# Attention layer with windowed, dilated and latent heads, gating and normalization

A Trainium2 kernel in Tile, and a series of changes to it. Each change is traced through the code, then its result is given.

The first phase projects the input with TensorE matmuls on high and low F32R halves into PSUM `mm` tiles, and spills queries, keys, values and gates to DRAM scratch. Guard work interleaved with the gate projections finds a per-query maximum, stored negated in `nmd`. For each of four head pairs `attend` then sums a mask product, X cross terms and Y terms with ALiBi rows and `nmd` in an `s` bank; ScalarE writes the exponential to an `e` tile, and `pv` multiplies it with values into `o` while elementwise adds build the row sums in `acc`. `attend3` treats the latent heads, `divide` normalizes, and a last projection with layer normalization writes the output. `Order` and `InOrder` chain the instructions of an engine, `chain` holds pv work behind the scoring, and the scheduler adds semaphores and slot waits.

## The inputs

The reference program's inputs, by name, type and shape:

~~~text
x: float32 [1, 2048, 1024]
w_in: float32 [1024, 2976]
q_norm_g: float32 [256]
w_uq: float32 [256, 768]
kv_norm_g: float32 [128]
w_ukv: float32 [128, 1024]
w_o: float32 [1024, 1024]
ln_g: float32 [1024]
ln_b: float32 [1024]
~~~

## The kernel

This version passes the check below. Parts that the changes do not touch are left out, as marked.

~~~python
from collections import deque
from contextlib import ExitStack
import numpy as np
import concourse.bass as bass
import concourse.tile as tile
from concourse import mybir
F32 = mybir.dt.float32
F32R = mybir.dt.float32r
BF16 = mybir.dt.bfloat16
AF = mybir.ActivationFunctionType
ALU = mybir.AluOpType
AX = mybir.AxisListType
PSUM = bass.MemoryType.PSUM
DRAM = bass.MemoryType.DRAM
P = 128
S = 2048
D = 1024
KT = D // P
NC = 4
CH = S // NC
NB = S // P
HEADS = 8
PAIRS = HEADS // 2
NEG = -1.0e30
LN_EPS = 1e-5
RMS_EPS = 1e-6
HOLD = 12
UQE = 20
SCB = 4
GFIRST = 4
GPAUSE = 6
LEAD = 42
TA = 0.22
TB = 0.28
TC = 0.22
TD = 0.25
K1T = (4, 6, 8)
WOT = (16, 18.5, 21, 26.5, 25.5, 28)
MARG = 2.5
MXT = 3
SPL = 8
XSB = 2
W1 = 1
LT = (1, 2, 3, 4, 5, 6, 7, 14, 13, 20, 26)
KT3 = (1, 2, 13, 14, 15, 16)
T2 = 0.4
G2 = 1
AD = lambda kb, h: kb % 3 == 1
PV = 0
EPD = 1
EPL = 0
WP = 0
WL = 2
OB = 2
LEAD4 = 98
ALPHA = 2.0 ** 0.25
SCALE_B = 96.0 ** -0.5
INV_FREQ = [
    "0x1.0000000000000p+0", "0x1.1feb340000000p-1", "0x1.43d1360000000p-2", "0x1.6c310e0000000p-3",
    "0x1.99999a0000000p-4", "0x1.ccab860000000p-5", "0x1.030dc40000000p-5", "0x1.235a720000000p-6",
    "0x1.47ae140000000p-7", "0x1.7089380000000p-8", "0x1.9e7c6e0000000p-9", "0x1.d22a500000000p-10",
    "0x1.0624de0000000p-10", "0x1.26d42c0000000p-11", "0x1.4b96be0000000p-12", "0x1.74eea60000000p-13",
]
MT = {"cq": (0, 1), "ckv": (2,), "ak": (3, 4, 5, 6), "aq": (7, 8, 9, 10), "ag": (11, 12, 13, 14), "bg": (15, 16, 17, 18)}
NMT = 19
def f32(ap):
    return ap.bitcast(F32)
def dma(eng, out, in_):
    out, in_ = (f32(t) if t.dtype == F32R else t for t in (out, in_))
    eng.dma_start(out=out, in_=in_)
def strip(ap):
    return ap.rearrange("p (r i) -> p i r", r=16)
def flat(ap):
    return ap
def nat(ap):
    return ap.rearrange("p (i r) -> p i r", r=16)
def n1(t, n, m=1):
    return t[:, n * P : (n + m) * P]
def n2(t, c, v, m=1):
    return t[:, c * CH : (c + m) * CH].rearrange("p (j v) -> p v j", v=4)[:, v]
def n3(t, r):
    return t.rearrange("p (j r) -> p r j", r=16)[:, r]
def s1(t, n, m=1):
    c, b = n // 4, n % 4
    return t[:, c * CH : (c + 1) * CH].rearrange("p (r b i) -> p b r i", r=16, b=4)[:, b : b + m]
def s2(t, c, v, m=1):
    return t.rearrange("p (c u v i) -> p v c u i", c=4, u=4, v=4)[:, v, c : c + m]
def s3(t, r):
    return t.rearrange("p (c r i) -> p r c i", c=4, r=16)[:, r]
class Order:
    def __init__(self, tc):
        self.tc = tc
        self.prev = None
        self.side = deque()
        self.every = 1.0
        self.debt = 0.0
    def _pin(self, ins):
        if self.prev is not None:
            self.tc.add_manual_dep(
# ... lines 100 to 102 left out
    def matmul(self, out, lhsT, rhs, start, stop):
        self._pin(self.tc.nc.tensor.matmul(out, lhsT, rhs, start=start, stop=stop))
    def transpose(self, out, in_, ident):
        self._pin(self.tc.nc.tensor.transpose(out, in_, ident))
    def plan(self, work, span):
        self.flush()
        self.side = deque(work)
        self.every = span / max(1, len(work))
        self.debt = 0.0
    def tick(self, units=1.0):
        self.debt += units
        while self.side and self.debt >= self.every:
            self.debt -= self.every
            self.side.popleft()()
    def flush(self):
        while self.side:
            self.side.popleft()()
class InOrder:
    def __init__(self, tc, engine):
        self.tc, self.engine, self.prev = tc, engine, None
    def __getattr__(self, name):
        def call(*args, **kwargs):
            ins = getattr(self.engine, name)(*args, **kwargs)
            if self.prev is not None:
                self.tc.add_manual_dep(
# ... lines 128 to 132 left out
def body(ctx, tc, a, out):
    nc = tc.nc
    pe, act = Order(tc), InOrder(tc, nc.scalar)
    dram = ctx.enter_context(tc.tile_pool(name="dram", bufs=1, space=DRAM))
    def scratch(name, shape):
        return dram.tile(shape, F32, name=name)
    aqn, aqh, aql = (scratch(n, [512, S]) for n in ("aqn", "aqh", "aql"))
    akh, akl = scratch("akh", [512, S]), scratch("akl", [512, S])
    cnh, cnl = scratch("cnh", [384, S]), scratch("cnl", [384, S])
    ali = scratch("ali", [HEADS, 5, S])
    av = scratch("av", [S, 512])
    gat = scratch("gat", [D, S])
    qnh, qnl = scratch("qnh", [512, S]), scratch("qnl", [512, S])
    qrh, qrl = scratch("qrh", [256, S]), scratch("qrl", [256, S])
    knh, knl = scratch("knh", [512, S]), scratch("knl", [512, S])
    ssq, rms = scratch("ssq", [2, S]), scratch("rms", [2, S])
    krh, krl = scratch("krh", [32, S]), scratch("krl", [32, S])
    bv = scratch("bv", [S, 512])
    mixd = scratch("mixd", [D, S])
    mdr = scratch("mdr", [PAIRS, 3, 2, S])
    nmd = scratch("nmd", [PAIRS, 2, S])
    sums = scratch("sums", [2 * PAIRS * NC, 2, CH])
    const = ctx.enter_context(tc.tile_pool(name="const", bufs=1))
    ident = const.tile([P, P], F32, name="ident")
    dma(nc.scalar, out=ident, in_=a["ident"])
    identb = const.tile([P, P], BF16, name="identb")
    nc.vector.tensor_copy(identb, ident)
    ones = const.tile([P, 64], F32, name="ones")
    nc.vector.memset(ones, 1.0)
    msk = const.tile([P, 3, 512], BF16, name="msk")
    mxb = const.tile([P, 512], BF16, name="mxb")
    bigp = ctx.enter_context(tc.tile_pool(name="bigp", bufs=1))
    def big(shape, dt, name):
        return bigp.tile(shape, dt, tag="big", name=name, bufs=16)
    def three(o, lh, ll, rh, rl, n):
        seq = [(lh, rh), (ll, rh), (lh, rl)]
        for k in range(n):
# ... lines 170 to 172 left out
    def run(gen):
        for _ in gen:
            pe.tick()
    def drain(gen):
        for _ in gen:
            pass
    def load_pair(p, sync=nc.sync, room=None):
        d = {}
        cols = slice(p * P, (p + 1) * P)
        def rows(h):
            return slice((2 * p + h) * 64, (2 * p + h) * 64 + 64)
        def kx(h):
            t = d["KX", h] = big([P, S], F32R, "KX")
            dma(sync, out=t[0:64, :], in_=akh[rows(h), :])
            dma(sync, out=t[64:128, :], in_=akl[rows(h), :])
        def qx(h):
            t = d["QX", h] = big([P, S], F32R, "QX")
            dma(sync, out=t[0:64, :], in_=aql[rows(h), :])
            dma(sync, out=t[64:128, :], in_=aqh[rows(h), :])
        def ky(h):
            t = d["KY", h] = big([67, S], F32R, "KY")
            dma(sync, out=t[0:64, :], in_=akh[rows(h), :])
            dma(sync, out=t[64:67, :], in_=ali[2 * p + h, 0:3, :])
        def qy(h):
            t = d["QY", h] = big([67, S], F32R, "QY")
            dma(sync, out=t[0:64, :], in_=aqh[rows(h), :])
            dma(sync, out=t[64:66, :], in_=ali[2 * p + h, 3:5, :])
            dma(sync, out=t[66:67, :], in_=nmd[p, h : h + 1, :])
        def vb():
            t = d["vb"] = room() if room else big([P, NB, P], F32, "vb")
            for c in range(4):
                dma(sync, out=t[:, 4 * c : 4 * c + 4, :],
                    in_=av.rearrange("(c j v) d -> c j v d", c=4, v=4)[c, :, :, cols])
        def vc():
            t = d["vc"] = big([P, NB, P], F32, "vc")
            dma(sync, out=t, in_=av.rearrange("(j r) d -> j r d", r=16)[:, :, cols])
        def va():
            t = d["va"] = room()
            dma(sync, out=t, in_=av.rearrange("(n p) d -> p n d", p=P)[:, :, cols])
        return d, [lambda h=h, f=f: f(h) for h in range(2) for f in (kx, qx, ky, qy)] + [vb, vc, va]
    with ExitStack() as p1:
        wp = p1.enter_context(tc.tile_pool(name="wp", bufs=2))
        ps = p1.enter_context(tc.tile_pool(name="ps", bufs=1, space=PSUM))
# ... lines 216 to 218 left out
        def room_x(c):
            xt.append([[big([P, 4, CH], F32R, f"x{w}{c}{g}") for g in range(2)] for w in "hl"])
        for c in range(NC - 1):
            room_x(c)
        def xh(c, k):
            return xt[c][0][k // 4][:, k % 4, :]
        def xl(c, k):
            return xt[c][1][k // 4][:, k % 4, :]
        def mm():
            return ps.tile([P, CH], F32, tag="mm", name="mm", bufs=6)
        def load_w(j, pool=None, tags=("wh", "wl"), parts=1):
            pool = pool or wp
            h = pool.tile([P, KT, P], F32R, tag=tags[0], name="wh")
            l = pool.tile([P, KT, P], F32R, tag=tags[1], name="wl")
            n = KT // parts
            for i in range(parts):
                ks = slice(i * n, (i + 1) * n)
                t = wp.tile([P, KT, P], F32, tag="ws", name="ws")
# ... lines 237 to 240 left out
        def m_tile(w, c):
            o = mm()
            run(three(o, lambda k: w[0][:, k, :], lambda k: w[1][:, k, :],
                      lambda k: xh(c, k), lambda k: xl(c, k), KT))
            return o
        def spill(st, o, hi_d, lo_d, rows, cols, scale=1.0):
            h = st.tile([P, CH], F32R, tag="hi", name="hi")
            l = st.tile([P, CH], F32R, tag="lo", name="lo")
# ... lines 249 to 252 left out
        def spill_times(st, o, r, hi_d, lo_d, rows, cols):
            t = st.tile([P, CH], F32, tag="sc", name="sc", bufs=SCB)
            nc.vector.tensor_mul(t, o, r)
            spill(st, t, hi_d, lo_d, rows, cols)
        def spill_q(st, o, rows, cols):
            h = st.tile([P, CH], F32R, tag="hi", name="hi")
            l = st.tile([P, CH], F32R, tag="lo", name="lo")
            hs = st.tile([P, CH], F32R, tag="sc", name="hs", bufs=SCB)
# ... lines 261 to 266 left out
        def keys(st, i, w):
            for c in range(NC):
                spill(st, m_tile(w, c), akh, akl, slice(i * P, (i + 1) * P), slice(c * CH, (c + 1) * CH))
        with ExitStack() as p1a:
            sm = p1a.enter_context(tc.tile_pool(name="sm", bufs=1))
            st = p1a.enter_context(tc.tile_pool(name="sta", bufs=3))
            def load_x(c):
                st = {}
                def load(k):
                    st[k] = (xraw[k // 4][:, k % 4 : k % 4 + 2, :] if c == 0 else
                             sm.tile([P, 2, CH], F32, tag="xs", name="xs", bufs=XSB))
                    n = 1 if (c, k) == (0, 0) else 2
                    for i in range(0, 2, n):
                        dma(nc.sync, out=st[k][:, i : i + n, :], in_=a["xs"][c][:, k + i : k + i + n, :])
                def split(k):
                    t = st[k - k % 2][:, k % 2, :]
                    act.copy(xh(c, k), t)
                    eng = nc.vector if c == 0 or k == 7 or (c == 1 and k % 2) else nc.gpsimd
                    eng.tensor_sub(xl(c, k), t, f32(xh(c, k)))
                return ([lambda k=k: load(k) for k in range(0, KT, 2)], [lambda k=k: split(k) for k in range(KT)])
            gain = sm.tile([P, 3], F32, name="gain")
            dma(act, out=gain, in_=a["gain"])
            w3 = [(sm.tile([P, KT, P], F32R, name=f"w{j}h"), sm.tile([P, KT, P], F32R, name=f"w{j}l")) for j in range(2)]
            w3.append((wp.tile([P, KT, P], F32R, tag="wh", name="wh"), wp.tile([P, KT, P], F32R, tag="wl", name="wl")))
            def load_w3(j, k):
                dma(nc.sync, out=wraw[j // 2][:, j % 2, k : k + 2], in_=a["wi"][j][:, k : k + 2])
            def split_w3(j, k):
                h, l = (t[:, k : k + 2] for t in w3[j])
                t = wraw[j // 2][:, j % 2, k : k + 2]
                act.copy(h, t)
                nc.gpsimd.tensor_sub(l, t, f32(h))
# ... lines 298 to 311 left out
            onq = sm.tile([P, 1], F32, name="onq")
            nc.vector.memset(onq, 1.0)
            late = deque()
            for c in range(NC):
# ... lines 316 to 329 left out
                for j in range(3):
                    o = m_tile(w3[j], c) if c else o3[j]
                    q = sm.tile([P, CH], F32, tag="sq", name="sq", bufs=4)
# ... lines 333 to 336 left out
                    if j != 1:
                        v = ps.tile([1, CH], F32, tag="nm", name="nm", bufs=2)
                    def square_sum(j=j, cols=cols, v=v, q=q):
                        pe.matmul(v, onq, q, start=(j != 1), stop=(j != 0))
                        if j:
                            t = sm.tile([1, CH], F32, tag="ssq", name="ssq")
# ... lines 343 to 349 left out
        krp = krs_.enter_context(tc.tile_pool(name="krp", bufs=1))
        kr = krp.tile([P, NB, 32], F32, name="kr")
        rkv = krp.tile([P, NB], F32, name="rkv")
        def inverse_roots():
            v = krp.tile([P, 2, NB], F32, name="msq")
# ... lines 355 to 358 left out
            r = krp.tile([P, 2, NB], F32, name="rrt")
# ... lines 360 to 367 left out
        with ExitStack() as p1v:
            vp = p1v.enter_context(tc.tile_pool(name="vp", bufs=1))
            st = p1v.enter_context(tc.tile_pool(name="stv", bufs=1))
            wvs = []
            for hf in range(2):
                wv = [vp.tile([P, KT, 272], F32R, name=f"{t}{hf}") for t in ("vh", "vl")]
                for k in range(0, KT, 2):
                    t = wp.tile([P, KT * P], F32, tag="ws", name="wu")
# ... lines 376 to 382 left out
            for hf in range(2):
# ... lines 384 to 386 left out
                for n in range(NB):
# ... lines 388 to 393 left out
                    v = st.tile([P, CH], F32, tag="v", name="v", bufs=2)
# ... lines 395 to 398 left out
        def load_up(pool, name, cols):
            h = pool.tile([P, cols], F32R, name=name + "h")
            l = pool.tile([P, cols], F32R, name=name + "l")
            for s in range(0, cols, 512):
                t = wp.tile([P, KT * P], F32, tag="ws", name="wu")
                dma(nc.sync, out=t[:, 0:512], in_=a[name][:, s : s + 512])
                nc.scalar.copy(h[:, s : s + 512], t[:, 0:512])
                nc.gpsimd.tensor_sub(l[:, s : s + 512], t[:, 0:512], f32(h[:, s : s + 512]))
            return h, l
        def load_cn(pool, j, c, bufs):
            cols = slice(c * CH, (c + 1) * CH)
            h = pool.tile([P, CH], F32R, tag=f"ch{j}", name="ch", bufs=bufs)
            dma(nc.sync, out=h, in_=cnh[j * P : (j + 1) * P, cols])
            l = pool.tile([P, CH], F32R, tag=f"cl{j}", name="cl", bufs=bufs)
            dma(nc.sync, out=l, in_=cnl[j * P : (j + 1) * P, cols])
            return h, l
        with ExitStack() as p1k:
            up = p1k.enter_context(tc.tile_pool(name="upk", bufs=1))
            st = p1k.enter_context(tc.tile_pool(name="stk", bufs=3))
            for h in range(4):
                cols = slice(h * CH, (h + 1) * CH)
                af = st.tile([5 * HEADS, CH], F32, tag="v", name="af", bufs=2)
                dma(nc.sync, out=af, in_=a["ali"][:, cols])
                ar = st.tile([5 * HEADS, CH], F32R, tag="hi", name="ar")
                nc.scalar.copy(ar, af)
                dma(nc.sync, out=ali.rearrange("h r s -> (h r) s")[:, cols], in_=ar)
            wukv = load_up(up, "wukv", 1024)
            cosk = up.tile([P, NB, 32], F32, name="cosk")
            dma(nc.scalar, out=cosk, in_=a["cosk"])
            sink = up.tile([P, NB, 32], F32, name="sink")
            dma(nc.scalar, out=sink, in_=a["sink"])
            krs = st.tile([P, NB, 32], F32, tag="sc", name="krs", bufs=SCB)
            nc.gpsimd.tensor_mul(krs[:, :, 0:16], kr[:, :, 16:32], sink[:, :, 0:16])
            nc.gpsimd.tensor_mul(krs[:, :, 16:32], kr[:, :, 0:16], sink[:, :, 16:32])
            nc.gpsimd.tensor_mul(kr, kr, cosk)
            nc.gpsimd.tensor_add(kr, kr, krs)
            third = load_w(MT["ak"][2])
            keys(st, 1, second)
            def ukv(c):
                cols = slice(c * CH, (c + 1) * CH)
                ck = []
                def load():
                    ck.append(load_cn(up, 2, c, 2))
                    r = up.tile([P, CH], F32, tag="rk", name="rk", bufs=2)
                    dma(nc.sync, out=r, in_=rms[1, cols].partition_broadcast(P))
                    ck.append(r)
# ... lines 445 to 450 left out
                def up_v(b):
# ... lines 452 to 456 left out
                    v = st.tile([P, CH], F32, tag="v", name="v", bufs=2)
# ... lines 458 to 463 left out
                def rot():
# ... lines 465 to 467 left out
                    h = st.tile([P, CH], F32R, tag="hi", name="kh")[0:32, :]
                    l = st.tile([P, CH], F32R, tag="lo", name="kl")[0:32, :]
# ... lines 470 to 486 left out
        with ExitStack() as p1q:
            up = p1q.enter_context(tc.tile_pool(name="upq", bufs=1))
            st = p1q.enter_context(tc.tile_pool(name="stq", bufs=2))
            wuq = load_up(up, "wuq", 1536)
            def uq(c):
                cols = slice(c * CH, (c + 1) * CH)
                pre, rot = [], {}
                def load():
                    pre.extend([load_cn(up, 0, c, 2), load_cn(up, 1, c, 2)])
                    for n in ("cosq", "sinq"):
                        t = up.tile([P, CH], F32, tag=n, name=n)
                        dma(nc.sync, out=t, in_=a[n][:, cols])
                        pre.append(t)
                def up_q(m):
# ... lines 501 to 508 left out
                    t = st.tile([P, CH], F32, tag="sc", name="rr", bufs=SCB)
                    nc.vector.tensor_mul(t, o, r)
                    s = st.tile([P, CH], F32, tag="sc", name="rsh", bufs=SCB)
# ... lines 512 to 516 left out
                def spill_rot(m):
                    spill(st, rot[m], qrh, qrl, slice((m - 4) * P, (m - 3) * P), cols)
                def load_r():
                    r = up.tile([P, CH], F32, tag="rq", name="rq")
                    dma(nc.sync, out=r, in_=rms[0, cols].partition_broadcast(P))
                    pre.append(r)
# ... lines 523 to 540 left out
        with ExitStack() as p1g:
            gp = p1g.enter_context(tc.tile_pool(name="gp", bufs=1))
            bias = gp.tile([P, 12, 256], F32, name="bias")
            perm = gp.tile([P, 2, P], F32, name="perm")
            def pause():
                pass
            def guard(p):
                todo, tiles = [], []
                def load():
                    kh = gp.tile([P, S], F32R, tag="kh", name="kh")
                    qh = gp.tile([P, S], F32R, tag="qh", name="qh")
# ... lines 552 to 557 left out
                    tiles.extend((kh, qh, gp.tile([P, 3, 32], F32, tag="m", name="m", bufs=2)))
                    fill(*tiles)
                def fill(kh, qh, m):
                    for h in range(2):
                        e = 2 * p + h + 4
# ... lines 563 to 572 left out
                def block(g):
                    o = ps.tile([P, 512], F32, tag="nm", name="mx", bufs=2)
# ... lines 575 to 581 left out
                def last():
# ... lines 583 to 587 left out
                    t = gp.tile([32, 3, P], F32, tag="mt", name="mt")
# ... lines 589 to 598 left out
                    u = gp.tile([32, 3, P], F32, tag="mu", name="mu")
                    dma(nc.sync, out=u, in_=mdr[p].rearrange("a h (s j) -> (h s) a j", j=P))
                    nm = gp.tile([32, P], F32R, tag="nmx", name="nmx")
# ... lines 602 to 610 left out
            for n, (i, c) in enumerate(seq):
# ... lines 612 to 617 left out
                if n == 12:
                    nc.vector.memset(mxb[:, 0:384], 0.0)
                    for dst, src, w_ in [(msk[:, k, :], a["mst"][:, k, :], 512) for k in range(3)] + [(mxb[:, 384:512], a["mxm"], 128)]:
                        t = gp.tile([P, CH], F32, tag="v", name="mst", bufs=3)
                        dma(nc.sync, out=t[:, 0:w_], in_=src)
                        nc.gpsimd.tensor_copy(dst, t[:, 0:w_])
                if n == GFIRST:
                    items = []
                    for p, (_, blocks, last) in enumerate(work):
                        items += blocks + ([work[p + 1][0]] if p + 1 < PAIRS else []) + [pause] * 3 + [last]
                        items += [pause] * GPAUSE
                    pe.plan(items, (30 - GFIRST) * 24 - 1)
                o = m_tile(w[i], c)
                if n == 30:
                    gl = big([P, 2, CH], F32, "gl")
                g = gp.tile([P, CH], F32, tag="v", name="g", bufs=3) if n < 30 else gl[:, n - 30, :]
                (act if n == 31 else nc.scalar).activation(g, o, AF.Silu)
                dma(nc.sync, out=gat[i * P : (i + 1) * P, c * CH : (c + 1) * CH], in_=g)
                for k in {25: range(4), 27: range(4, 8), 29: (8,), 31: (9,)}.get(n, ()):
                    loads[k]()
            pe.flush()
            act.activation(perm[:, 0, 0:1], perm[:, 0, 0:1], AF.Exp)
    sp = InOrder(tc, nc.sync)
    dve = InOrder(tc, nc.vector) if PV else nc.vector
    with ExitStack() as p24:
        ep = p24.enter_context(tc.tile_pool(name="ep", bufs=1))
        ps = p24.enter_context(tc.tile_pool(name="ps2", bufs=1, space=PSUM))
        def exps():
            return ep.tile([P, 512], F32, tag="e", name="e", bufs=10)
        def spsum():
            return ps.tile([P, 512], F32, tag="s", name="s", bufs=4)
        def xpsum(name):
            return ps.tile([P, 512], F32, tag="x", name=name, bufs=4 - OB)
        due = []
        def later(units, f):
            due.append([units, f])
        def go_on(w):
            for d in due:
                d[0] -= w
            for d in [d for d in due if d[0] <= 0]:
                due.remove(d)
                d[1]()
        held = []
        def chain(stream, g, three=False):
            stream = list(stream)
            for n in range(0, len(stream), g):
                two = stream[n : n + g]
                for s_, r_, w in two:
                    s_(w)
                    go_on(w)
                left = sum(w for _, _, w in two) * (1 - (TA + TB + TC if three else 2 * T2))
                k = len(held)
                for i in range(k):
                    held.pop(0)()
                    pe.tick(left * (1 - TD if i else TD) if k == 2 and three else left / k)
                if not k:
                    pe.tick(left)
                held.extend(r_ for _, r_, _ in two)
        def finish():
            while held:
                held.pop(0)()
        K1 = lambda n: (lambda t: n1(t, n))
        K2 = lambda c, v: (lambda t: n2(t, c, v))
# ... lines 681 to 684 left out
        cut = lambda lo, hi: (lambda o: o[:, lo:hi])
        def pv(o, vt, items, es, first, last):
            for i, (of, blk, lo, hi) in enumerate(items):
                for h in range(2):
                    pe.matmul(of(o[64 * h : 64 * h + 64, :]), vt[:, blk, 64 * h : 64 * h + 64], es[h][:, lo:hi],
                              start=(first and i == 0), stop=(last and i == len(items) - 1))
        def divide(acc, cols, y, view, i, then):
# ... lines 692 to 694 left out
            t = ep.tile([P, 512], F32, tag="e", name="ls", bufs=10)
            act.copy(t, l)
            u = ep.tile([P, 8], F32, tag="u", name="u", bufs=2)
            for h in range(2):
                dma(act, out=u[64 * h : 64 * h + 64, :], in_=t[64 * h : 64 * h + 1, :])
            r = ep.tile([P, 512], F32, tag="r", name="r", bufs=2)
            def invert():
                dve.reciprocal(u, u)
                dma(sp, out=sums[i].rearrange("h (p j) -> (h p) j", j=8), in_=u)
                later(1.5, spread)
            def spread():
                dma(sp, out=r, in_=sums[i].unsqueeze(1).to_broadcast([2, 64, CH]))
                later(1.5, finish)
            def finish():
                dve.tensor_mul(view(y), view(y), r if view is flat else strip(r))
                later(1, then)
            later(1, invert)
        def attend(p, d):
            acc, osum = [], []
            def scores(h, which, blocks):
                n = sum(w for _, _, w in blocks)
                s = spsum()
                pe.matmul(s[:, 0:n], identb, msk[:, which, 0:n], start=True, stop=False)
                for kq in ("X", "Y"):
                    kt_, qt = d["K" + kq, h], d["Q" + kq, h]
                    off = 0
                    for i, (kf, qf, w) in enumerate(blocks):
                        pe.matmul(s[:, off : off + w], kf(kt_), qf(qt), start=False,
                                  stop=(kq == "Y" and i == len(blocks) - 1))
                        off += w
                e = exps()
                act.activation(e[:, 0:n], s[:, 0:n], AF.Exp, scale=0.125)
                return e
            stream = []
            def unit(specs, finish):
                es, box = [], []
                def s_(i, w):
                    es.append([])
                    for h in range(2):
                        es[i].append(scores(h, specs[i][0], specs[i][1]))
                        pe.tick(w * T2)
                def r_(i):
                    if i == 0:
                        box.append(ps.tile([P, 512], F32, tag="o", name="o", bufs=OB))
                    pv(box[0], d[specs[i][3]], specs[i][2], es[i], i == 0, i == len(specs) - 1)
                    if i == len(specs) - 1:
                        finish(box[0], es)
                for i in range(len(specs)):
                    stream.append((lambda w, i=i: s_(i, w), lambda i=i: r_(i), 1.0))
            for v in range(4):
# ... lines 745 to 751 left out
                def finish(o, es, v=v):
                    if v == 0:
                        acc.extend(ep.tile([P, S], F32, tag="acc", name="acc", bufs=2) for _ in range(2))
                        osum.extend(ep.tile([P, 512], F32, tag="osum", name="osum", bufs=5) for _ in range(4))
                    for h in range(2):
                        dst = acc[h].rearrange("p (c u v i) -> p v c u i", c=4, u=4, v=4)[:, v]
                        x1, x2 = (e[h].rearrange("p (c u i) -> p c u i", c=4, u=4) for e in es[0:2])
                        x3 = es[2][h].rearrange("p (u c i) -> p c u i", c=4, u=4)
                        nc.gpsimd.tensor_add(dst, x1, x3)
                        nc.gpsimd.tensor_add(dst[:, 1:4], dst[:, 1:4], x2[:, 0:3])
                    ov = o.rearrange("p (c u i) -> p c u i", c=4, u=4)
                    for c in range(4):
                        dst = osum[c].rearrange("p (u v i) -> p v u i", u=4, v=4)[:, v]
                        nc.vector.tensor_copy(dst, ov[:, c])
                unit([t1, t2, t3], finish)
            for c in range(4):
# ... lines 768 to 772 left out
                if c:
                    t2[1].append((K1(n - 1), Q1(n, 1), 128))
                    t2[2].append((cut(0, 128), n - 1, 384, 512))
                def finish(o, es, c=c):
                    for h in range(2):
                        dst = acc[h][:, c * CH : (c + 1) * CH].rearrange("p (r b i) -> p b r i", r=16, b=4)
                        x1, x2 = (e[h].rearrange("p (b r i) -> p b r i", b=4, r=16) for e in es)
                        eng = nc.gpsimd if h < WP or (h < WL and p == PAIRS - 1) else nc.vector
                        eng.tensor_add(dst, dst, x1)
                        eng.tensor_add(dst[:, 1:4], dst[:, 1:4], x2[:, 0:3])
                        if c:
                            eng.tensor_add(dst[:, 0], dst[:, 0], x2[:, 3])
                    dst = osum[c].rearrange("p (r b i) -> p b r i", r=16, b=4)
                    nc.vector.tensor_add(dst, dst, o.rearrange("p (b r i) -> p b r i", b=4, r=16))
                    later(W1, lambda: epilogue(c))
                unit([t1, t2], finish)
            def epilogue(c):
                cols = slice(c * CH, (c + 1) * CH)
                g = ep.tile([P, 512], F32, tag="g", name="g", bufs=3)
                dma(sp, out=g, in_=gat[p * P : (p + 1) * P, cols])
                nc.vector.tensor_mul(nat(g), strip(osum[c]), nat(g))
                divide(acc, cols, g, nat, p * NC + c,
                       lambda: dma(sp, out=mixd[p * P : (p + 1) * P, cols], in_=g))
            return stream
        def load_k2(p, h):
            t = big([P, S], F32R, "k2")
            ks[p, 2, h] = t
            dma(sp, out=t[0:64, :], in_=knh[(2 * p + h) * 64 : (2 * p + h) * 64 + 64, :])
            dma(sp, out=t[64:128, :], in_=krh.unsqueeze(0).to_broadcast([2, 32, S]))
# ... lines 802 to 807 left out
        def load_v(p):
            t = big([P, NB, P], F32, "vl")
            ks[p, "v"] = t
            dma(sp, out=t, in_=bv.rearrange("(n p) d -> p n d", p=P)[:, :, p * P : (p + 1) * P])
# ... lines 812 to 818 left out
        def quarter():
            if not quarters:
                quarters.extend((ep.tile([P, 4, CH], F32R, tag="va", name="q3", bufs=2), 0))
            quarters[1] += 1
            return quarters[0][:, quarters[1] % 4, :]
# ... lines 824 to 837 left out
        def guard3(i):
            p, Q = steps[i]
            box = {}
            def load():
                qs[i] = load_q(p, Q)
                box["m"] = ep.tile([P, 8, 4], F32, tag="m", name="m3", bufs=2)
            def one(h, j, kc):
# ... lines 845 to 856 left out
                if (h, j, kc) == (1, 3, Q):
                    box["r"] = ep.tile([P, 8], F32, tag="mr", name="mr", bufs=2)
                    dve.tensor_reduce(out=box["r"], in_=m[:, :, 0 : Q + 1], op=ALU.max, axis=AX.X)
            def last():
# ... lines 861 to 863 left out
                t = ep.tile([8, P], F32R, tag="mt", name="mt3", bufs=2)
# ... lines 865 to 870 left out
        def attend3(i):
# ... lines 872 to 875 left out
            acc = [ep.tile([P, CH], F32, tag="osum", name="ac", bufs=5) for h in range(2)]
# ... lines 877 to 879 left out
            def span(kb):
                j = max(0, kb - 4 * Q)
                return j * 128, 512 - j * 128
            def s_(kb, w):
                lo, n = span(kb)
                kc = slice(kb * P, (kb + 1) * P)
                ss = [spsum() for h in range(2)]
                for h in range(2):
                    s = ss[h]
                    pe.matmul(s[:, 0:n], k1[h][:, kc], q1[h][:, lo:512], start=True, stop=False)
                    pe.matmul(s[:, 0:n], k2[h][:, kc], q2[h][:, lo:512], start=False, stop=False)
                    if h == 0:
                        pe.tick(w * TA)
                    if kb >= 4 * Q:
                        pe.matmul(s[:, 0:128], identb, msk[:, 2, 0:128], start=False, stop=False)
                    if h:
                        pe.tick(w * TB)
                for h in range(2):
                    b = 64 * h
                    pe.matmul(ss[h][:, 0:n], k3[b : b + 33, kc], q3[b : b + 33, lo:512], start=False, stop=True)
                pe.tick(w * TC)
                for h in range(2):
                    e = exps()
                    act.activation(e[:, 0:n], ss[h][:, 0:n], AF.Exp, scale=SCALE_B)
                    tiles[kb].append(e)
            def r_(kb):
                lo, n = span(kb)
                if kb == 0:
                    box.append(ps.tile([P, 512], F32, tag="o", name="o3", bufs=OB))
# ... lines 909 to 923 left out
            def epilogue():
                cols = slice(Q * CH, (Q + 1) * CH)
                rows = slice(512 + p * P, 512 + (p + 1) * P)
                g = ep.tile([P, 512], F32, tag="g", name="g3", bufs=3)
                dma(sp, out=g, in_=gat[rows, cols])
                dve.tensor_mul(g, box[0], g)
                later(EPL, lambda: divide(acc, slice(0, CH), g, flat, (PAIRS + p) * NC + Q,
                                          lambda: dma(sp, out=mixd[rows, cols], in_=g)))
# ... lines 932 to 935 left out
        for i, (p, Q) in enumerate(steps):
# ... lines 937 to 946 left out
            hold = last
            lasts.append(last)
        work.append(hold)
        count = len(work)
        points = [(0, LEAD)] + [(sum(weight[:i]) - MARG, work.index(l) + 1) for i, l in enumerate(lasts)]
        points[1] = (0, max(LEAD, points[1][1]))
        points = points[1:]
        hull = [points[0]]
        while hull[-1] != points[-1]:
            x, y = hull[-1]
            hull.append(max((q for q in points if q[0] > x), key=lambda q: ((q[1] - y) / (q[0] - x), q[0])))
        points = hull
        done = 0
        def ahead(units):
            nonlocal done
            n = max(0, int(np.interp(units, *zip(*points))) - done)
            done += n
            return [work.popleft() for _ in range(n)]
        def room():
            return ep.tile([P, NB, P], F32, tag="va", name="va", bufs=2)
        cur, loads = load_pair(0, sp, room)
        cur.update(first)
        later(2, loads[-1])
        for p in range(PAIRS):
            stream = attend(p, cur)
# ... lines 972 to 985 left out
        def load_wo(g):
            for hl in range(2):
                wo[hl].append(big([P, 2, D], F32R, "wo"))
            t = ep.tile([P, 2, D], F32, tag="acc", name="wos", bufs=2)
            dma(sp, out=t, in_=a["wo"][:, 2 * g : 2 * g + 2, :])
            def split(k, cs):
                h, l = (wo[hl][g][:, k, cs] for hl in range(2))
                act.copy(h, t[:, k, cs])
                nc.gpsimd.tensor_sub(l, t[:, k, cs], f32(h))
            for x in range(4):
                later(2.5 + x / 2, lambda x=x: split(x // 2, slice(x % 2 * 512, x % 2 * 512 + 512)))
        def load_mix(g):
            t = ep.tile([P, KT, 256], F32, tag="va", name="mf", bufs=2) if g == order[0] else big([P, KT, 256], F32, "mf")
            dma(sp, out=t, in_=mixd.rearrange("(k p) s -> p k s", p=P)[:, :, g * 256 : (g + 1) * 256])
            h = big([P, KT, 256], F32R, "mh")
            l = ep.tile([P, KT, 256], F32R, tag="acc", name="ml", bufs=2) if g == order[0] else big([P, KT, 256], F32R, "ml")
            def split(k):
                act.copy(h[:, k : k + 2], t[:, k : k + 2])
                nc.gpsimd.tensor_sub(l[:, k : k + 2], t[:, k : k + 2], f32(h[:, k : k + 2]))
            for k in range(0, KT, 2):
                later(MXT + k / 4, lambda k=k: split(k))
            return h, l
        def load_rows(n):
            t = (big([P, 2, D], F32, "xz") if n % 2 else ep.tile([P, 2, D], F32, tag="acc", name="xz", bufs=2))
            dma(sp, out=t[:, 0, :], in_=a["x"][n * P : (n + 1) * P, :])
            return t
        units = 0
        for i, (p, Q) in enumerate(steps):
            units += weight[i]
            pe.plan(ahead(units), weight[i])
            if Q == NC - 2 and p + 1 < PAIRS:
                for t, f in zip(K1T, (lambda p=p: load_k1(p + 1, 0), lambda p=p: load_k1(p + 1, 1), lambda p=p: load_v(p + 1))):
                    later(t, f)
            if i == len(steps) - 4:
                mix = []
# ... lines 1021 to 1025 left out
        ln = ep.tile([P, 2, D], F32, tag="va", name="ln", bufs=2)
# ... lines 1027 to 1030 left out
        eps = ep.tile([P, 1], F32, name="eps")
        nc.vector.memset(eps, LN_EPS)
        def norm(n, t, stt, cut):
            z = t[:, 1, :]
            mv = ep.tile([P, 2], F32, tag="mv", name="mv", bufs=2)
            nc.vector.bn_aggr(out=mv, in_=stt)
            rs = ep.tile([P, 3], F32, tag="rs4", name="rs4", bufs=2)
            mu, var, r, h, neg = mv[:, 0:1], mv[:, 1:2], rs[:, 0:1], rs[:, 1:2], rs[:, 2:3]
            act.activation(r, var, AF.Sqrt, bias=eps)
            nc.vector.tensor_scalar_mul(neg, mu, -1.0)
            nc.vector.tensor_scalar_add(var, var, LN_EPS)
            nc.vector.reciprocal(r, r)
            nc.vector.scalar_tensor_tensor(out=h, in0=var, scalar=r, in1=r, op0=ALU.mult, op1=ALU.mult)
            nc.vector.tensor_scalar(out=h, in0=h, scalar1=-0.5, scalar2=1.5, op0=ALU.mult, op1=ALU.add)
            nc.vector.tensor_mul(r, r, h)
            for fs, left in ((slice(0, cut), True), (slice(cut, D), False)):
                g, b = lng[:, fs], lnb[:, fs]
                if left:
                    nc.vector.scalar_tensor_tensor(out=z[:, fs], in0=z[:, fs], scalar=mu, in1=g, op0=ALU.subtract, op1=ALU.mult)
                    nc.vector.scalar_tensor_tensor(out=z[:, fs], in0=z[:, fs], scalar=r, in1=b, op0=ALU.mult, op1=ALU.add)
                else:
                    act.activation(z[:, fs], z[:, fs], AF.Identity, bias=neg)
                    nc.gpsimd.tensor_mul(z[:, fs], z[:, fs], g)
                    act.mul(z[:, fs], z[:, fs], r)
                    nc.gpsimd.tensor_add(z[:, fs], z[:, fs], b)
                dma(sp, out=out[n * P : (n + 1) * P, fs], in_=z[:, fs])
        for i, g in enumerate(order):
            mh, ml = cur
            for b in range(2):
# ... lines 1060 to 1067 left out
                stt = ep.tile([P, 4, 6], F32, tag="st", name="st4", bufs=2)
                parts = [(x, x + 256) for x in range(0, D, 256)] if end else [(0, CH), (CH, D)]
                for x, (lo, hi) in enumerate(parts):
                    fs = slice(lo, hi)
                    y = spsum()[:, 0 : hi - lo]
                    drain(three(y, lambda k: mh[:, k, blk], lambda k: ml[:, k, blk],
                                lambda k: wo[0][k // 2][:, k % 2, fs], lambda k: wo[1][k // 2][:, k % 2, fs], KT))
                    nc.vector.scalar_tensor_tensor(out=t[:, 1, fs], in0=t[:, 0, fs], scalar=ALPHA, in1=y,
                                                   op0=ALU.mult, op1=ALU.add)
                    nc.vector.bn_stats(out=stt[:, x, :], in_=t[:, 1, fs])
                    go_on(4 / len(parts))
                norm(n, t, stt[:, 0 : len(parts), :], 768 if end else CH)
def constants():
    f = np.float32
    inv = np.array([float.fromhex(v) for v in INV_FREQ], dtype=f)
    ang = (np.arange(S, dtype=f)[:, None] * inv[None, :]).astype(np.float64)
    cos, sin = np.cos(ang).astype(f), np.sin(ang).astype(f)
    cos = np.concatenate([cos, cos], 1)
    sin = np.concatenate([-sin, sin], 1)
    order = np.arange(S).reshape(4, 32, 16).transpose(0, 2, 1).reshape(-1)
    c = {}
    c["cosq"], c["sinq"] = np.tile(cos.T, (4, 1)), np.tile(sin.T, (4, 1))
    for n, v in (("cosk", cos), ("sink", sin)):
        c[n] = v.reshape(NB, P, 32).transpose(1, 0, 2)
    j = np.arange(P)
    j1 = j.reshape(8, 16).T.reshape(-1)
    j2 = j.reshape(32, 4).T.reshape(-1)
    st = []
    for q in (j1, j2, j):
        cur = np.where(j[:, None] <= q[None, :], 0.0, NEG)
        prev = np.where(j[:, None] >= q[None, :], 0.0, NEG)
        st.append(np.concatenate([cur, cur if q is j else prev] * 2, 1))
    c["mst"] = np.stack(st, 1)
    c["mxm"] = np.where(j[:, None] >= j[None, :], 0.0, NEG)
    rel = j[:, None] + 128 - np.arange(256)[None, :]
    c["bias"] = np.stack([np.where((rel >= 0) & (rel <= 128), -8.0 * 2.0 ** -e * rel, NEG) for e in range(-3, 9)], 1)
    c["perm"] = np.stack([j[:, None] == q[None, :] for q in (j1, j2)], 1)
    rows, one = [], np.ones(S)
    for h in range(HEADS):
        k = 8.0 * 2.0 ** -(h + 1) * np.arange(S)
        q = 8.0 * 2.0 ** -(h + 1) * order
        rows += [k, one, one, one, -q]
    c["ali"] = np.stack(rows, 0)
    c["ident"] = np.eye(P, dtype=f)
    return {k: np.ascontiguousarray(v.astype(f)) for k, v in c.items()}
def layout(x, w_in, q_norm_g, w_uq, kv_norm_g, w_ukv, w_o, ln_g, ln_b):
    x, w_in = np.asarray(x)[0], np.asarray(w_in)
    w_uq, w_ukv, w_o = np.asarray(w_uq), np.asarray(w_ukv), np.asarray(w_o)
    d = {"x": x}
    d["xs"] = x.reshape(4, CH, KT, P).transpose(0, 3, 2, 1)
    cols = np.concatenate([w_in[:, 2048:2432], w_in[:, 512:1024], w_in[:, 0:512], w_in[:, 1536:2048], w_in[:, 2464:2976]], 1)
    d["wi"] = cols.reshape(KT, P, NMT, P).transpose(2, 1, 0, 3)
    wv = np.concatenate([w_in[:, 1024:1536], w_in[:, 2432:2464]], 1)
    d["wv"] = wv.reshape(KT, P, 2, 272).transpose(2, 1, 0, 3)
    q = w_uq.reshape(256, HEADS, 96)
    q = np.concatenate([q[:, :, :64].reshape(256, 512), q[:, :, 64:].reshape(256, 256)], 1)
    d["wuq"] = q.reshape(2, P, 768).transpose(1, 0, 2).reshape(P, 1536)
    kv = w_ukv.reshape(128, HEADS, 128)
    d["wukv"] = np.concatenate([kv[:, :, :64].reshape(128, 512), kv[:, :, 64:].reshape(128, 512)], 1)
    d["wo"] = w_o.reshape(KT, P, D).transpose(1, 0, 2)
    d["gain"] = np.concatenate([np.asarray(q_norm_g), np.asarray(kv_norm_g)]).reshape(3, P).T
    d["lng"], d["lnb"] = np.asarray(ln_g), np.asarray(ln_b)
    return {k: np.ascontiguousarray(v) for k, v in d.items()}
def kernel(**inputs):
# ... lines 1132 to 1135 left out
    aps = {k: nc.dram_tensor(k, v.shape, mybir.dt.from_np(v.dtype), kind="ExternalInput").ap() for k, v in arrays.items()}
    out = nc.dram_tensor("out_0_dram", (S, D), F32, kind="ExternalOutput").ap()
# ... lines 1138 to 1142 left out
~~~

## The check

Each version is built for the chip and then run in the instruction-level simulator with its race detector on. The run must end, and the outputs must be finite and agree with the reference within bounds. A version can fail by a data race (a PSUM bank conflict among them), a semaphore race, a deadlock, NaN or inf, wrong values, a read of memory that it has not written, or a refusal by the build. The simulator fills memory that was never written with NaN and refuses most reads of bytes that still belong to an earlier tile. Tile gives a tile its slot at its first write; tiles of one tag take their slots in the order in which the code first writes them, while other ready work may be reordered; a deadlock over slots is found when the kernel is built.

## Change 1, to the kernel above

~~~diff
--- before.py
+++ after.py
@@ -39,6 +39,9 @@
 MARG = 2.5
 MXT = 3
 SPL = 8
+UADD = 2
+LAG = 1
+LATE = lambda p, which, h: p < 3 or which
 XSB = 2
 W1 = 1
 LT = (1, 2, 3, 4, 5, 6, 7, 14, 13, 20, 26)
@@ -63,6 +66,7 @@
 ]
 MT = {"cq": (0, 1), "ckv": (2,), "ak": (3, 4, 5, 6), "aq": (7, 8, 9, 10), "ag": (11, 12, 13, 14), "bg": (15, 16, 17, 18)}
 NMT = 19
+DBG = None
 def f32(ap):
     return ap.bitcast(F32)
 def dma(eng, out, in_):
@@ -666,7 +670,7 @@
                     s_(w)
                     go_on(w)
                 left = sum(w for _, _, w in two) * (1 - (TA + TB + TC if three else 2 * T2))
-                k = len(held)
+                k = max(0, len(held) - (0 if three else LAG))
                 for i in range(k):
                     held.pop(0)()
                     pe.tick(left * (1 - TD if i else TD) if k == 2 and three else left / k)
@@ -714,16 +718,31 @@
             def scores(h, which, blocks):
                 n = sum(w for _, _, w in blocks)
                 s = spsum()
-                pe.matmul(s[:, 0:n], identb, msk[:, which, 0:n], start=True, stop=False)
+                late = LATE(p, which, h)
+                if not late:
+                    pe.matmul(s[:, 0:n], identb, msk[:, which, 0:n], start=True, stop=False)
                 for kq in ("X", "Y"):
                     kt_, qt = d["K" + kq, h], d["Q" + kq, h]
                     off = 0
                     for i, (kf, qf, w) in enumerate(blocks):
-                        pe.matmul(s[:, off : off + w], kf(kt_), qf(qt), start=False,
+                        pe.matmul(s[:, off : off + w], kf(kt_), qf(qt), start=bool(late and kq == "X" and i == 0),
                                   stop=(kq == "Y" and i == len(blocks) - 1))
                         off += w
                 e = exps()
                 act.activation(e[:, 0:n], s[:, 0:n], AF.Exp, scale=0.125)
+                if late:
+                    pat = ((1, 16), (16, 8)), ((1, 4), (4, 32)), ((1, 128),)
+                    for first, sign in ((0, 1), (1, -1)) if which < 2 else ((0, 1),):
+                        m = n // 128
+                        v = e[:, 0:n].rearrange("p (b j) -> p b j", j=128)[:, first::2] if which < 2 else (
+                            e[:, 0:n].rearrange("p (b j) -> p b j", j=128))
+                        w = v.shape[1]
+                        if which < 2:
+                            v = v.rearrange("p b (r i) -> p b r i", r=pat[which][0][1])
+                            v = v if w > 1 else v[:, 0]
+                        nc.gpsimd.affine_select(out=v, in_=v, compare_op=ALU.is_ge, fill=0.0, base=0,
+                                                pattern=[[0, w]] * (w > 1) + [[sign * x, y] for x, y in pat[which]],
+                                                channel_multiplier=-sign)
                 return e
             stream = []
             def unit(specs, finish):
@@ -757,8 +776,9 @@
                         dst = acc[h].rearrange("p (c u v i) -> p v c u i", c=4, u=4, v=4)[:, v]
                         x1, x2 = (e[h].rearrange("p (c u i) -> p c u i", c=4, u=4) for e in es[0:2])
                         x3 = es[2][h].rearrange("p (u c i) -> p c u i", c=4, u=4)
-                        nc.gpsimd.tensor_add(dst, x1, x3)
-                        nc.gpsimd.tensor_add(dst[:, 1:4], dst[:, 1:4], x2[:, 0:3])
+                        eng = nc.vector if h < UADD else nc.gpsimd
+                        eng.tensor_add(dst, x1, x3)
+                        eng.tensor_add(dst[:, 1:4], dst[:, 1:4], x2[:, 0:3])
                     ov = o.rearrange("p (c u i) -> p c u i", c=4, u=4)
                     for c in range(4):
                         dst = osum[c].rearrange("p (u v i) -> p v u i", u=4, v=4)[:, v]
@@ -1077,6 +1097,10 @@
                     nc.vector.bn_stats(out=stt[:, x, :], in_=t[:, 1, fs])
                     go_on(4 / len(parts))
                 norm(n, t, stt[:, 0 : len(parts), :], 768 if end else CH)
+    if DBG is not None:
+        loc = locals()
+        for nm, ap in DBG.items():
+            nc.sync.dma_start(out=ap, in_=loc[nm])
 def constants():
     f = np.float32
     inv = np.array([float.fromhex(v) for v in INV_FREQ], dtype=f)
~~~

The change masks late units in `scores` with `affine_select` after the exponential, holds back pv work by `LAG`, and moves the first accumulator adds to `nc.vector`. Two things are to be checked: whether every disallowed entry of `e`, whatever its exponential, is zero before any reader takes it, and whether the ten slots of tag `e` suffice for the order of writes under `LAG`.

For late units `scores` skips the `msk` matmul, so a later key keeps its raw score when `act.activation(e[:, 0:n], s[:, 0:n], AF.Exp, scale=0.125)` runs. The `ali` rows put `8.0 * 2.0 ** -(h + 1)` per position into that score: 4 for head 0, 0.5 after the scale. `n2` takes keys four positions apart, so for the first query of a 128-key block the last key lies 508 positions ahead, 254 above its own key. `nmd` shifts the whole query, and the `bias` table admits only `rel` from 0 to 128, so no later key lowers it. Exp leaves fp32 near 88.7, and the activation writes inf into `e`.

`affine_select` makes the comparisons of `cur` and `prev` and puts 0.0 there before pv and the adds read, so a chip would pass no inf on. The check fails the inf itself, in the activation's result.

`LAG` leaves one item held. Even with groups of two, three held and two new items own ten `e` tiles on ten slots, and the adds of `finish`, which also keep the tiles of popped items of their unit, wait for no later exponential, so that place holds.

Verdict: it produces NaN or inf.

Result: the version produced NaN or inf.

~~~text
NonfiniteError: dt.float32@s_5752_set:[[512, 128], [1, 512]]_acted has 6946 nonfinite elements, 10.5987548828125%
~~~

## Change 2, to the kernel above

This one passes the check and is taken as given; a later change starts from it.

~~~diff
--- before.py
+++ after.py
@@ -719,11 +719,24 @@
                     kt_, qt = d["K" + kq, h], d["Q" + kq, h]
                     off = 0
                     for i, (kf, qf, w) in enumerate(blocks):
-                        pe.matmul(s[:, off : off + w], kf(kt_), qf(qt), start=False,
+                        pe.matmul(s[:, off : off + w], kf(kt_), qf(qt), start=bool(late and kq == "X" and i == 0),
                                   stop=(kq == "Y" and i == len(blocks) - 1))
                         off += w
                 e = exps()
                 act.activation(e[:, 0:n], s[:, 0:n], AF.Exp, scale=0.125)
+                if late:
+                    pat = ((1, 16), (16, 8)), ((1, 4), (4, 32)), ((1, 128),)
+                    for first, sign in ((0, 1), (1, -1)) if which < 2 else ((0, 1),):
+                        m = n // 128
+                        v = e[:, 0:n].rearrange("p (b j) -> p b j", j=128)[:, first::2] if which < 2 else (
+                            e[:, 0:n].rearrange("p (b j) -> p b j", j=128))
+                        w = v.shape[1]
+                        if which < 2:
+                            v = v.rearrange("p b (r i) -> p b r i", r=pat[which][0][1])
+                            v = v if w > 1 else v[:, 0]
+                        nc.gpsimd.affine_select(out=v, in_=v, compare_op=ALU.is_ge, fill=0.0, base=0,
+                                                pattern=[[0, w]] * (w > 1) + [[sign * x, y] for x, y in pat[which]],
+                                                channel_multiplier=-sign)
                 return e
             stream = []
             def unit(specs, finish):
~~~

## Change 3, on top of change 2

~~~diff
--- before.py
+++ after.py
@@ -39,6 +39,11 @@
 MARG = 2.5
 MXT = 3
 SPL = 8
+LEVELS = 4
+NL = 2**LEVELS - 1
+UADD = 2
+LAG = 1
+LATE = lambda p, which, h: p < 3 or which
 XSB = 2
 W1 = 1
 LT = (1, 2, 3, 4, 5, 6, 7, 14, 13, 20, 26)
@@ -63,6 +68,7 @@
 ]
 MT = {"cq": (0, 1), "ckv": (2,), "ak": (3, 4, 5, 6), "aq": (7, 8, 9, 10), "ag": (11, 12, 13, 14), "bg": (15, 16, 17, 18)}
 NMT = 19
+DBG = None
 def f32(ap):
     return ap.bitcast(F32)
 def dma(eng, out, in_):
@@ -139,7 +145,7 @@
     aqn, aqh, aql = (scratch(n, [512, S]) for n in ("aqn", "aqh", "aql"))
     akh, akl = scratch("akh", [512, S]), scratch("akl", [512, S])
     cnh, cnl = scratch("cnh", [384, S]), scratch("cnl", [384, S])
-    ali = scratch("ali", [HEADS, 5, S])
+    ali, later_ = scratch("ali", [HEADS, 5, S]), scratch("later", [2, NL, S])
     av = scratch("av", [S, 512])
     gat = scratch("gat", [D, S])
     qnh, qnl = scratch("qnh", [512, S]), scratch("qnl", [512, S])
@@ -190,14 +196,16 @@
             dma(sync, out=t[0:64, :], in_=aql[rows(h), :])
             dma(sync, out=t[64:128, :], in_=aqh[rows(h), :])
         def ky(h):
-            t = d["KY", h] = big([67, S], F32R, "KY")
+            t = d["KY", h] = big([67 + NL, S], F32R, "KY")
             dma(sync, out=t[0:64, :], in_=akh[rows(h), :])
             dma(sync, out=t[64:67, :], in_=ali[2 * p + h, 0:3, :])
+            dma(sync, out=t[67 : 67 + NL, :], in_=later_[0])
         def qy(h):
-            t = d["QY", h] = big([67, S], F32R, "QY")
+            t = d["QY", h] = big([67 + NL, S], F32R, "QY")
             dma(sync, out=t[0:64, :], in_=aqh[rows(h), :])
             dma(sync, out=t[64:66, :], in_=ali[2 * p + h, 3:5, :])
             dma(sync, out=t[66:67, :], in_=nmd[p, h : h + 1, :])
+            dma(sync, out=t[67 : 67 + NL, :], in_=later_[1])
         def vb():
             t = d["vb"] = room() if room else big([P, NB, P], F32, "vb")
             for c in range(4):
@@ -417,11 +425,12 @@
             st = p1k.enter_context(tc.tile_pool(name="stk", bufs=3))
             for h in range(4):
                 cols = slice(h * CH, (h + 1) * CH)
-                af = st.tile([5 * HEADS, CH], F32, tag="v", name="af", bufs=2)
+                af = st.tile([5 * HEADS + 2 * NL, CH], F32, tag="v", name="af", bufs=2)
                 dma(nc.sync, out=af, in_=a["ali"][:, cols])
-                ar = st.tile([5 * HEADS, CH], F32R, tag="hi", name="ar")
+                ar = st.tile([5 * HEADS + 2 * NL, CH], F32R, tag="hi", name="ar")
                 nc.scalar.copy(ar, af)
-                dma(nc.sync, out=ali.rearrange("h r s -> (h r) s")[:, cols], in_=ar)
+                dma(nc.sync, out=ali.rearrange("h r s -> (h r) s")[:, cols], in_=ar[0 : 5 * HEADS])
+                dma(nc.sync, out=later_.rearrange("h r s -> (h r) s")[:, cols], in_=ar[5 * HEADS :])
             wukv = load_up(up, "wukv", 1024)
             cosk = up.tile([P, NB, 32], F32, name="cosk")
             dma(nc.scalar, out=cosk, in_=a["cosk"])
@@ -666,7 +675,7 @@
                     s_(w)
                     go_on(w)
                 left = sum(w for _, _, w in two) * (1 - (TA + TB + TC if three else 2 * T2))
-                k = len(held)
+                k = max(0, len(held) - (0 if three else LAG))
                 for i in range(k):
                     held.pop(0)()
                     pe.tick(left * (1 - TD if i else TD) if k == 2 and three else left / k)
@@ -714,7 +723,9 @@
             def scores(h, which, blocks):
                 n = sum(w for _, _, w in blocks)
                 s = spsum()
-                pe.matmul(s[:, 0:n], identb, msk[:, which, 0:n], start=True, stop=False)
+                late = LATE(p, which, h)
+                if not late:
+                    pe.matmul(s[:, 0:n], identb, msk[:, which, 0:n], start=True, stop=False)
                 for kq in ("X", "Y"):
                     kt_, qt = d["K" + kq, h], d["Q" + kq, h]
                     off = 0
@@ -1090,6 +1101,10 @@
                     nc.vector.bn_stats(out=stt[:, x, :], in_=t[:, 1, fs])
                     go_on(4 / len(parts))
                 norm(n, t, stt[:, 0 : len(parts), :], 768 if end else CH)
+    if DBG is not None:
+        loc = locals()
+        for nm, ap in DBG.items():
+            nc.sync.dma_start(out=ap, in_=loc[nm])
 def constants():
     f = np.float32
     inv = np.array([float.fromhex(v) for v in INV_FREQ], dtype=f)
@@ -1120,7 +1135,13 @@
         k = 8.0 * 2.0 ** -(h + 1) * np.arange(S)
         q = 8.0 * 2.0 ** -(h + 1) * order
         rows += [k, one, one, one, -q]
-    c["ali"] = np.stack(rows, 0)
+    t, ks, qs = np.arange(S), [], []
+    for b in range(LEVELS):
+        bit, head = t >> (10 - b) & 1, t >> (11 - b)
+        for v in range(2**b):
+            ks.append(NEG * ((head == v) & (bit == 1)))
+            qs.append(((head == v) & (bit == 0))[order])
+    c["ali"] = np.stack(rows + ks + qs, 0)
     c["ident"] = np.eye(P, dtype=f)
     return {k: np.ascontiguousarray(v.astype(f)) for k, v in c.items()}
 def layout(x, w_in, q_norm_g, w_uq, kv_norm_g, w_ukv, w_o, ln_g, ln_b):
~~~

The change adds `later_` rows to `KY` and `QY`, assigns `late` from `LATE` so that late units skip the mask matmul, and holds back pv work by `LAG`. Two things are to be checked: whether the `later_` rows add `NEG` only to scores of later keys and zero elsewhere, and whether the slots of tag `e` can be released in the order that `LAG` makes.

`constants` builds 15 row pairs. The key row holds `NEG` where `head == v` and the bit is 1; the query row holds 1 where `head == v` and the bit is 0, taken through `order` like `-q`. A product is nonzero only at the highest differing bit, with the key higher, so only later keys get `NEG`, once. Bits 10 to 7 cover all later 128-position blocks. Inside the block the ALiBi excess is at most 127 × 0.5 = 63.5, which leaves about 25 below 88.7 for the difference of the query-key products, and `affine_select` zeroes what remains disallowed. `ky` and `qy` write all 82 rows.

The first X matmul of a late unit has `start=True`. By the Trainium skill (PSUM — Partial Sum Buffer) it clears the bank's written bits, so the other X blocks overwrite and Y adds.

`chain` pops all of `held` but one. Even with groups of two, three held and two new items own ten `e` tiles on ten slots. Item n + 5, or n + 4 beside an `ls` tile of `divide`, asks for item n's slots; that item's pv and its unit's adds need no exponential past item n + 2, and score matmuls that stand before that pv need only `s` banks, freed by exponentials before the asker. No release waits for the asker.

Verdict: it passes the check.

Result: the version passed the check.

## Change 4, on top of change 3

~~~diff
--- before.py
+++ after.py
@@ -723,9 +723,7 @@
             def scores(h, which, blocks):
                 n = sum(w for _, _, w in blocks)
                 s = spsum()
-                late = LATE(p, which, h)
-                if not late:
-                    pe.matmul(s[:, 0:n], identb, msk[:, which, 0:n], start=True, stop=False)
+                pe.matmul(s[:, 0:n], identb, msk[:, which, 0:n], start=True, stop=False)
                 for kq in ("X", "Y"):
                     kt_, qt = d["K" + kq, h], d["Q" + kq, h]
                     off = 0
@@ -781,8 +779,9 @@
                         dst = acc[h].rearrange("p (c u v i) -> p v c u i", c=4, u=4, v=4)[:, v]
                         x1, x2 = (e[h].rearrange("p (c u i) -> p c u i", c=4, u=4) for e in es[0:2])
                         x3 = es[2][h].rearrange("p (u c i) -> p c u i", c=4, u=4)
-                        nc.gpsimd.tensor_add(dst, x1, x3)
-                        nc.gpsimd.tensor_add(dst[:, 1:4], dst[:, 1:4], x2[:, 0:3])
+                        eng = nc.vector if h < UADD else nc.gpsimd
+                        eng.tensor_add(dst, x1, x3)
+                        eng.tensor_add(dst[:, 1:4], dst[:, 1:4], x2[:, 0:3])
                     ov = o.rearrange("p (c u i) -> p c u i", c=4, u=4)
                     for c in range(4):
                         dst = osum[c].rearrange("p (u v i) -> p v u i", u=4, v=4)[:, v]
~~~

The change issues the mask matmul in `scores` unconditionally, drops the assignment of `late` there, and moves the first accumulator adds to `nc.vector`. Two things are to be checked: whether `late`, still read in `scores`, is bound to a value that keeps the `msk` product in `s`, and whether the adds into `acc` finish reading each `e` tile before its slot is reused.

Without `late = LATE(p, which, h)`, `scores` reads the name of the enclosing `body`, bound by `late = deque()`, which is false when empty and true otherwise. If it is empty, every X and Y matmul has `start=False` and adds onto the product of `identb` and `msk`; the select is skipped, and the `later_` rows add `NEG` only to later keys, which causality excludes anyway. If it held entries, the first X matmul would on a chip clear the bank's written bits and the `msk` product would be overwritten. Then `later_` sends the exponentials of later blocks to zero, and `affine_select`, with the comparisons of `mst`, zeroes the rest. On a chip both values mask every disallowed entry, and here `late` is empty, since `while late:` pops every entry.

`UADD = 2` puts both heads' adds on `nc.vector`. `finish` runs in the unit's last `r_`, and a tile is released only after all its accessors, these adds included. With ten slots and two tiles an item, item n + 5 (or n + 4 beside an `ls` tile of `divide`) asks for item n's slots, while the adds read items up to n + 2. In `finish` they precede the `osum` copies and touch only `e` and `acc`, so they wait for no pv of their unit and for no later exponential.

Verdict: it passes the check.

Result: the version passed the check.

## Change 5, on top of change 3

~~~diff
--- before.py
+++ after.py
@@ -205,7 +205,6 @@
             dma(sync, out=t[0:64, :], in_=aqh[rows(h), :])
             dma(sync, out=t[64:66, :], in_=ali[2 * p + h, 3:5, :])
             dma(sync, out=t[66:67, :], in_=nmd[p, h : h + 1, :])
-            dma(sync, out=t[67 : 67 + NL, :], in_=later_[1])
         def vb():
             t = d["vb"] = room() if room else big([P, NB, P], F32, "vb")
             for c in range(4):
@@ -781,8 +780,9 @@
                         dst = acc[h].rearrange("p (c u v i) -> p v c u i", c=4, u=4, v=4)[:, v]
                         x1, x2 = (e[h].rearrange("p (c u i) -> p c u i", c=4, u=4) for e in es[0:2])
                         x3 = es[2][h].rearrange("p (u c i) -> p c u i", c=4, u=4)
-                        nc.gpsimd.tensor_add(dst, x1, x3)
-                        nc.gpsimd.tensor_add(dst[:, 1:4], dst[:, 1:4], x2[:, 0:3])
+                        eng = nc.vector if h < UADD else nc.gpsimd
+                        eng.tensor_add(dst, x1, x3)
+                        eng.tensor_add(dst[:, 1:4], dst[:, 1:4], x2[:, 0:3])
                     ov = o.rearrange("p (c u i) -> p c u i", c=4, u=4)
                     for c in range(4):
                         dst = osum[c].rearrange("p (u v i) -> p v u i", u=4, v=4)[:, v]
~~~

The change drops the load of `later_[1]` into `QY` and moves the first accumulator adds from `nc.gpsimd` to `nc.vector`. Two things are to be checked: whether every row of `QY` that the Y matmul in `scores` reads has been written, and whether the adds on `nc.vector` read `e` only after `affine_select` has finished with it.

`qy` creates `big([67 + NL, S], F32R, "QY")`, which is 82 partitions. The three remaining loads write rows 0 to 63, 64 to 65 and row 66, so rows 67 to 81 have no writer. The Y matmul takes `kf(kt_)` and `qf(qt)`; the views `n1` to `n3` and `s1` to `s3` cut and rearrange the free dimension alone, so all 82 rows are contracted. `big` has sixteen slots under one tag, and `room_x` put x tiles 128 partitions high into them earlier. Fifteen rows of a reused slot still belong to such a tile, and the first Y matmul of pair 0 reads them.

The simulator refuses that read. A chip would be harmed too: rows 67 to 81 of `KY` still carry `NEG`, so leftover x values enter the scores times -1e30.

The adds on `nc.vector` read the same `e` tiles that `affine_select` rewrites in place, and the tracked dependency on the tile puts them after it. That place holds, and it lies behind the exponential of the scores that already failed.

Verdict: it reads memory that it has not written, or goes out of bounds.

Result: the version read memory that it had not written, or went out of bounds.

~~~text
RuntimeError: Attempt to read data for sbuf tensor QY_5405 (id: 539) accessed memory that's potentially conflicting with
  - xl01_110 (line 172, 
~~~

## Change 6, to the kernel above

~~~diff
--- before.py
+++ after.py
@@ -628,15 +628,12 @@
                         items += [pause] * GPAUSE
                     pe.plan(items, (30 - GFIRST) * 24 - 1)
                 o = m_tile(w[i], c)
-                if n == 30:
-                    gl = big([P, 2, CH], F32, "gl")
-                g = gp.tile([P, CH], F32, tag="v", name="g", bufs=3) if n < 30 else gl[:, n - 30, :]
-                (act if n == 31 else nc.scalar).activation(g, o, AF.Silu)
+                g = gp.tile([P, CH], F32, tag="v", name="g", bufs=3)
+                nc.scalar.activation(g, o, AF.Silu)
                 dma(nc.sync, out=gat[i * P : (i + 1) * P, c * CH : (c + 1) * CH], in_=g)
-                for k in {25: range(4), 27: range(4, 8), 29: (8,), 31: (9,)}.get(n, ()):
+                for k in {25: range(4), 27: range(4, 8), 29: range(8, 10)}.get(n, ()):
                     loads[k]()
             pe.flush()
-            act.activation(perm[:, 0, 0:1], perm[:, 0, 0:1], AF.Exp)
     sp = InOrder(tc, nc.sync)
     dve = InOrder(tc, nc.vector) if PV else nc.vector
     with ExitStack() as p24:
@@ -784,7 +781,7 @@
                             eng.tensor_add(dst[:, 0], dst[:, 0], x2[:, 3])
                     dst = osum[c].rearrange("p (r b i) -> p b r i", r=16, b=4)
                     nc.vector.tensor_add(dst, dst, o.rearrange("p (b r i) -> p b r i", b=4, r=16))
-                    later(W1, lambda: epilogue(c))
+                    later(1, lambda: epilogue(c))
                 unit([t1, t2], finish)
             def epilogue(c):
                 cols = slice(c * CH, (c + 1) * CH)
@@ -956,6 +953,7 @@
             x, y = hull[-1]
             hull.append(max((q for q in points if q[0] > x), key=lambda q: ((q[1] - y) / (q[0] - x), q[0])))
         points = hull
+        print(points)
         done = 0
         def ahead(units):
             nonlocal done
@@ -1003,7 +1001,7 @@
                 act.copy(h[:, k : k + 2], t[:, k : k + 2])
                 nc.gpsimd.tensor_sub(l[:, k : k + 2], t[:, k : k + 2], f32(h[:, k : k + 2]))
             for k in range(0, KT, 2):
-                later(MXT + k / 4, lambda k=k: split(k))
+                later(3 + k / 4, lambda k=k: split(k))
             return h, l
         def load_rows(n):
             t = (big([P, 2, D], F32, "xz") if n % 2 else ep.tile([P, 2, D], F32, tag="acc", name="xz", bufs=2))
~~~

The change stores the last two gate tiles from pool `gp` instead of `gl`, issues `loads[9]` at n == 29, drops the closing Exp, and prints `points`. Two things are to be checked: whether `big` has slots for both loads issued at n == 29 without a circular wait, and whether the last `g` tiles reach `gat` before their `gp` memory is reused.

The list that `load_pair` returns has eight K and Q loads, then `vb`, `vc` and `va`. So n == 25, 27 and 29 ask `big` for four, four and two slots, ten of sixteen, and `gl` asks for none. A slot held by an x tile is freed by the last `m_tile` that reads it. `pe.plan` spreads the guard items over 26 × 24 − 1 = 623 ticks from n == 4, inside tiles 4 to 29. Tiles 30 and 31 use `mm` banks drained by earlier Silus, and `v` slots (`bufs=3`) freed by the stores of tiles 27 and 28, all issued before `loads[8]`. Neither waits for `vb` or `vc`, so no circle closes.

Each store into `gat` is an accessor of its `g` tile, so memory of `gp` passes to `ep` only after it. `epilogue` reads `gat`, a tracked `dram` tile, after the same store.

The dropped Exp rewrote one column of `perm`; by the Trainium skill (ScalarE: Activation LUTs) the back end places a table load before any activation that needs one. `print(points)` emits no instruction.

Verdict: it passes the check.

Result: the version passed the check.

## Change 7, on top of change 3

~~~diff
--- before.py
+++ after.py
@@ -730,24 +730,11 @@
                     kt_, qt = d["K" + kq, h], d["Q" + kq, h]
                     off = 0
                     for i, (kf, qf, w) in enumerate(blocks):
-                        pe.matmul(s[:, off : off + w], kf(kt_), qf(qt), start=bool(late and kq == "X" and i == 0),
+                        pe.matmul(s[:, off : off + w], kf(kt_), qf(qt), start=False,
                                   stop=(kq == "Y" and i == len(blocks) - 1))
                         off += w
                 e = exps()
                 act.activation(e[:, 0:n], s[:, 0:n], AF.Exp, scale=0.125)
-                if late:
-                    pat = ((1, 16), (16, 8)), ((1, 4), (4, 32)), ((1, 128),)
-                    for first, sign in ((0, 1), (1, -1)) if which < 2 else ((0, 1),):
-                        m = n // 128
-                        v = e[:, 0:n].rearrange("p (b j) -> p b j", j=128)[:, first::2] if which < 2 else (
-                            e[:, 0:n].rearrange("p (b j) -> p b j", j=128))
-                        w = v.shape[1]
-                        if which < 2:
-                            v = v.rearrange("p b (r i) -> p b r i", r=pat[which][0][1])
-                            v = v if w > 1 else v[:, 0]
-                        nc.gpsimd.affine_select(out=v, in_=v, compare_op=ALU.is_ge, fill=0.0, base=0,
-                                                pattern=[[0, w]] * (w > 1) + [[sign * x, y] for x, y in pat[which]],
-                                                channel_multiplier=-sign)
                 return e
             stream = []
             def unit(specs, finish):
@@ -781,8 +768,9 @@
                         dst = acc[h].rearrange("p (c u v i) -> p v c u i", c=4, u=4, v=4)[:, v]
                         x1, x2 = (e[h].rearrange("p (c u i) -> p c u i", c=4, u=4) for e in es[0:2])
                         x3 = es[2][h].rearrange("p (u c i) -> p c u i", c=4, u=4)
-                        nc.gpsimd.tensor_add(dst, x1, x3)
-                        nc.gpsimd.tensor_add(dst[:, 1:4], dst[:, 1:4], x2[:, 0:3])
+                        eng = nc.vector if h < UADD else nc.gpsimd
+                        eng.tensor_add(dst, x1, x3)
+                        eng.tensor_add(dst[:, 1:4], dst[:, 1:4], x2[:, 0:3])
                     ov = o.rearrange("p (c u i) -> p c u i", c=4, u=4)
                     for c in range(4):
                         dst = osum[c].rearrange("p (u v i) -> p v u i", u=4, v=4)[:, v]
~~~

The change sets `start=False` on every X and Y matmul in `scores`, removes the `affine_select`, and moves the first accumulator adds to `nc.vector`. Two things are to be checked: whether the first matmul into `s` of a late unit overwrites what the bank held, and whether every disallowed score of a late unit is masked by what remains.

`LATE` is true for every unit of pairs 0 to 2, so there `scores` skips the `msk` matmul, the only one left with `start=True`; each X and Y matmul now has `start=False`. An `s` tile is [P, 512] fp32, one 2 KiB bank. Pool `ps` held `mm` with `bufs=6` and `nm` with `bufs=2`, all eight banks, so the four `s` banks of `ps2` lie on banks that matmuls of the first phase wrote. The Trainium skill (PSUM — Partial Sum Buffer) states that a matmul without `first_mm` adds where the written bit is set, and that bits stay set until a later `first_mm`. The first unit of pair 0 therefore sums onto bytes of an earlier tile. The simulator refuses that read, and a chip would add that tile's stale sums to the scores.

The second place is broken as well. The `later_` rows compare bits 10 to 7, so they mask only later 128-position blocks. Later keys inside the query's own block, and keys that `prev` excluded, keep their weight. That fault appears only in compared values; the refused read comes first, in the first late unit.

Verdict: it reads memory that it has not written, or goes out of bounds.

Result: the version read memory that it had not written, or went out of bounds.

~~~text
RuntimeError: Attempt to read data for psum tensor s_5761 (id: 373) accessed memory that's potentially conflicting with
  - mm_5483 (line 236, 
~~~
